# A change to a kernel

A Trainium2 kernel in Tile. Each change is traced through the code before it is run; then its result is given, and at the end why.

## The inputs

From the reference program:

~~~python
D_MODEL = 1024
BATCH = 1
SEQ = 1024
DEPTH = 1
D_MIX = D_MODEL
ATTN_HEADS = 8
ATTN_KV_HEADS = 2
ATTN_HEAD_DIM = 64
ATTN_GROUP = ATTN_HEADS // ATTN_KV_HEADS
WINDOW = 128
BLOCK = 128
N_BUCKETS = 32
MAX_DISTANCE = 128
GDN_HEADS = 4
GDN_HEAD_DIM = 128
CONV_K = 5
CHUNK = 64
N_DIR = 2
D_FF = 4 * D_MODEL
EPS = 1e-6
ATTN_Q = ATTN_HEADS * ATTN_HEAD_DIM
ATTN_KV = ATTN_KV_HEADS * ATTN_HEAD_DIM
GDN_W = GDN_HEADS * GDN_HEAD_DIM
D_IN = ATTN_Q + 2 * ATTN_KV + 4 * GDN_W + 2 * N_DIR * GDN_HEADS
SPLIT_POINTS = (ATTN_Q,
                ATTN_Q + ATTN_KV,
                ATTN_Q + 2 * ATTN_KV,
                ATTN_Q + 2 * ATTN_KV + 3 * GDN_W,
                ATTN_Q + 2 * ATTN_KV + 4 * GDN_W,
                ATTN_Q + 2 * ATTN_KV + 4 * GDN_W + N_DIR * GDN_HEADS)
kernel_name = "hymba_swa_gdn_relu2_encoder"
_drawn_inputs = setup_inputs
def setup_inputs(seed: int = 0) -> dict:
    key = jax.random.key(seed)
    ks = jax.random.split(key, 16)
    nrm = lambda k, shape, scale: jax.random.normal(k, shape, dtype=jnp.float32) * scale
    gain = lambda k, shape: 1.0 + 0.02 * jax.random.normal(k, shape, dtype=jnp.float32)
    dt = jnp.exp(jax.random.uniform(ks[7], (DEPTH, N_DIR, GDN_HEADS), minval=math.log(1e-3), maxval=math.log(1e-1)))
    return {
        "x": nrm(ks[0], (BATCH, SEQ, D_MODEL), 1.0),
        "norm_mix_w": gain(ks[1], (DEPTH, D_MODEL)),
        "w_in": nrm(ks[2], (DEPTH, D_MODEL, D_IN), D_MODEL ** -0.5),
        "rel_bias": nrm(ks[3], (N_BUCKETS, ATTN_HEADS), 0.5),
        "attn_sink": nrm(ks[4], (DEPTH, ATTN_HEADS), 1.0),
        "conv_w": nrm(ks[5], (DEPTH, CONV_K, 3 * GDN_W), CONV_K ** -0.5),
        "gdn_a_log": jnp.log(jax.random.uniform(ks[6], (DEPTH, N_DIR, GDN_HEADS), minval=1.0, maxval=16.0)),
        "gdn_dt_bias": dt + jnp.log(-jnp.expm1(-dt)),
        "gdn_norm_w": gain(ks[8], (DEPTH, GDN_HEAD_DIM)),
        "w_out": nrm(ks[9], (DEPTH, D_MIX, D_MODEL), D_MIX ** -0.5),
        "norm_ffn_w": gain(ks[10], (DEPTH, D_MODEL)),
        "w_ffn_in": nrm(ks[11], (DEPTH, D_MODEL, D_FF), D_MODEL ** -0.5),
        "w_ffn_out": nrm(ks[12], (DEPTH, D_FF, D_MODEL), D_FF ** -0.5),
        "norm_final_w": gain(ks[13], (D_MODEL,)),
    }
def setup_inputs(seed=0):
    import zlib
    import numpy as np
    out = dict(_drawn_inputs(seed))
    spreads = {}
    factors = {'norm_mix_w': 3.943,
     'attn_sink': 64.0,
     'gdn_norm_w': 6.504,
     'norm_ffn_w': 11.493,
     'norm_final_w': 20.031,
     'rel_bias': 3.047}
    for name, (base, spread) in spreads.items():
        noise = np.random.default_rng([zlib.crc32(name.encode()), seed]).standard_normal(out[name].shape)
        drawn = base * np.exp(spread * noise) if base else spread * noise
        out[name] = __import__('jax').numpy.asarray(drawn.astype(out[name].dtype))
    for name, factor in factors.items():
        out[name] = (out[name] * factor).astype(out[name].dtype)
    return out
~~~

## The kernel

This version passes the check below. Parts that the changes do not touch are left out, as marked.

~~~python
import contextlib
import itertools
import numpy as np
import concourse.bass as bass
import concourse.tile as tile
from concourse import mybir
from concourse.masks import make_identity
F32 = mybir.dt.float32
F32R = mybir.dt.float32r
BF16 = mybir.dt.bfloat16
AF = mybir.ActivationFunctionType
ALU = mybir.AluOpType
AX = mybir.AxisListType
P = 128
SEQ = 1024
D = 1024
NT = SEQ // P
NK = D // P
HALF = 512
GH = 4
DFF = 4096
EPS = 1e-6
WINDOW = 128
NBUCKETS = 32
MAXDIST = 128
NEG = -1e30
C_AQ, C_AK, C_AV = 0, 512, 640
C_GQ, C_GK, C_GV, C_Z, C_AB = 768, 1280, 1792, 2304, 2816
SECOND = ("P1", "P2", "P6", "P5", "P7", "P3", "P4")
SECOND_RIGHT = {"P1": "B11", "P2": "B21", "P6": "T2", "P5": "T1", "P7": "T3", "P3": "B22", "P4": "N4"}
# ... lines 31 to 44 left out
def weave(*streams):
    live = [[0.0, i, g, w] for i, (g, w) in enumerate(streams)]
    while live:
        s = min(live, key=lambda e: (e[0], e[1]))
        try:
            v = next(s[2])
            s[0] += v / s[3]
            yield v
        except StopIteration:
            live.remove(s)
def run(gen):
    for _ in gen:
        pass
def chain(*gens):
    for g in gens:
        yield from g
class Block:
    def __init__(self, tc, io):
        self.tc, self.nc, self.io = tc, tc.nc, io
        self.n = 0
    def name(self, tag):
        self.n += 1
        return f"{tag}_{self.n}"
    def buf(self, tag, bufs, shape, dt=F32):
        return self.pool.tile(list(shape), dt, name=self.name(tag), tag=tag, bufs=bufs)
    def pg(self, shape=(P, SEQ), dt=F32):
        return self.buf("pg", 24, shape, dt)
    def dbl(self, shape=(P, 2, SEQ), dt=F32):
        return self.buf("dbl", 2, shape, dt)
    def sc(self, shape=(P, SEQ), dt=F32):
        return self.buf("sc", 4, shape, dt)
    def wr(self, shape=(P, 4, 256), dt=F32):
        return self.buf("wr", 4, shape, dt)
    def wh(self, shape=(P, SEQ), dt=F32R):
        return self.buf("wh", 3, shape, dt)
    def wl(self, shape=(P, SEQ), dt=F32R):
        return self.buf("wl", 3, shape, dt)
    def pt(self, shape=(P, HALF), dt=F32):
        return self.buf("pt", 12, shape, dt)
    def small(self, shape, bufs=12, tag="sm", dt=F32):
        return self.few.tile(list(shape), dt, name=self.name(tag), tag=tag, bufs=bufs)
    def ps(self, tag, shape=(P, HALF)):
        return self.psum.tile(list(shape), F32, name=self.name(tag), tag=tag, bufs=4)
    def split(self, raw, h, l, eng=None):
        nc = self.nc
        a = nc.scalar.copy(out=h, in_=raw)
        b = (eng or nc.gpsimd).tensor_tensor(out=l, in0=raw, in1=h.bitcast(F32), op=ALU.subtract)
        return [a.ins, b.ins]
    def behind(self, instructions):
        stack = contextlib.ExitStack()
        for i in instructions:
            stack.enter_context(self.tc.issue_after(i))
        return stack
    def mm3(self, ps, wh, wl, xh, xl, first, last, onto=False):
        nc = self.nc
        nc.tensor.matmul(ps, wh, xh, start=first, stop=False, skip_group_check=onto)
        nc.tensor.matmul(ps, wh, xl, start=False, stop=False, skip_group_check=onto)
        return nc.tensor.matmul(ps, wl, xh, start=False, stop=last, skip_group_check=onto)
    def setup(self):
        nc, io, c = self.nc, self.io, self.const
        t = lambda name, shape, dt=F32: c.tile(list(shape), dt, name=name)
# ... lines 106 to 125 left out
    def setup2(self):
        nc, io, c = self.nc, self.io, self.const
        t = lambda name, shape, dt=F32: c.tile(list(shape), dt, name=name)
# ... lines 129 to 155 left out
        self.ssk, self.irk, self.rk2 = (self.head.tile([P, GH, NT], F32, name=n) for n in ("ssk", "irk", "rk2"))
        self.ssq = t("ssq", (P, GH, NT))
    def rstd(self, ss, out):
        nc = self.nc
        nc.gpsimd.tensor_scalar(out=ss, in0=ss, scalar1=1.0 / D, scalar2=EPS, op0=ALU.mult, op1=ALU.add)
        nc.gpsimd.tensor_tensor(out=out, in0=ss, in1=self.nhalf_exp[:, :1], op=ALU.pow)
    def load_x(self, t):
        x = self.pg((P, D))
        self.nc.sync.dma_start(out=x, in_=self.io["x"][0, t * P:(t + 1) * P, :])
        return x
    def norm_rows(self, x, dst=None):
        nc = self.nc
        ss, rs = self.small((P, 1)), self.small((P, 1))
        xs = dst if dst is not None else x
        scr = self.pt((P, D), BF16)
        nc.scalar.activation(out=scr, in_=x, func=AF.Square, accum_out=ss)
        self.rstd(ss, rs)
        nc.vector.tensor_scalar(out=xs, in0=x, scalar1=rs, scalar2=None, op0=ALU.mult)
        return xs
    def transpose_row(self, row, i, ps, k):
        self.nc.tensor.transpose(ps[:, i * P:(i + 1) * P], row[:, k * P:(k + 1) * P], self.ident)
    def split_rows(self, ps, w, k, out):
        nc = self.nc
        t = self.pg((P, 2, HALF), F32R)
        nc.scalar.activation(out=t[:, 0], in_=ps, func=AF.Copy, scale=w[:, k:k + 1])
        nc.vector.scalar_tensor_tensor(out=t[:, 1], in0=ps, scalar=w[:, k:k + 1], in1=t[:, 0].bitcast(F32),
                                       op0=ALU.mult, op1=ALU.subtract)
        out.append(t)
    def transpose_split(self, rows, w, pstag, out):
        for k in range(NK):
            ps = self.ps(pstag)
            for i in range(4):
                self.transpose_row(rows[i], i, ps, k)
            self.split_rows(ps, w, k, out)
            yield 0.5
    def transpose_first(self, rows, w, out):
        ps = [self.ps("psA" if k < 4 else "psB") for k in range(NK)]
        for i in range(4):
            for k in range(NK):
                self.transpose_row(rows[i], i, ps[k], k)
        for k in range(NK):
            self.split_rows(ps[k], w, k, out)
    def load_w(self, srcs):
        raws = []
        for kh in range(2):
            raw = self.wr()
            for sl, ap in srcs(kh):
                self.nc.sync.dma_start(out=raw[:, :, sl], in_=ap)
            raws.append(raw)
        return raws
    def w_cols(self, w, c0, n):
        return lambda kh: [(slice(0, n), w[kh * 512:(kh + 1) * 512, c0:c0 + n].rearrange("(k p) c -> p k c", p=P))]
    def split_w(self, raws, view):
        h, l = self.wh((P, NK, P)), self.wl((P, NK, P))
        for kh in range(2):
            self.split(view(raws[kh]), h[:, 4 * kh:4 * kh + 4, :], l[:, 4 * kh:4 * kh + 4, :])
        return h, l
    def gemm(self, ws, xs, pstag):
        ps = self.ps(pstag)
        for k in range(NK):
            self.mm3(ps, ws[0][:, k, :], ws[1][:, k, :], xs[k][:, 0], xs[k][:, 1], k == 0, k == NK - 1)
        return ps
    def pair(self, raws, order=None):
        ws = []
        for half in range(2):
            for i in range(2):
                if half == 0:
                    ws.append(self.split_w(raws, lambda r: r[:, :, i * P:(i + 1) * P]))
                yield i, half, self.gemm(ws[i], self.xt[half], "psA")
    def load_ab(self):
        raw = self.wr((P, NK, 16))
        self.nc.sync.dma_start(out=raw, in_=self.io["w_in"][0, :, C_AB:C_AB + 16].rearrange("(k p) c -> p k c", p=P))
        return raw
    def proj_ab(self, raw):
# ... lines 230 to 239 left out
        for half in range(2):
# ... lines 241 to 246 left out
            yield
        ps = self.ps("psB", (P, NT, 32))
        for c in range(NT):
            nc.tensor.transpose(ps[:, c, :], ab[:, c * P:(c + 1) * P], self.ident[0:32, 0:32])
        abt = self.small((P, NT, 32), bufs=1, tag="abt")
        nc.vector.tensor_copy(out=abt, in_=ps)
        nc.vector.tensor_tensor(out=abt[:, :, 0:16], in0=abt[:, :, 0:16], in1=abt[:, :, 16:32], op=ALU.add)
        self.gates(abt)
    def gates(self, ps):
        nc = self.nc
        c = self.const
        mk = lambda name: c.tile([P, NT, 8], F32, name=name)
        tmp = lambda: self.small((P, NT, 8), bufs=6, tag="gt")
        vt = nc.vector
        bc = lambda a: a.unsqueeze(1).to_broadcast([P, NT, 8])
        u, nb = tmp(), tmp()
        vt.tensor_tensor(out=u, in0=ps[:, :, 0:8], in1=bc(self.dtb), op=ALU.add)
# ... lines 264 to 284 left out
        vt.tensor_scalar(out=g, in0=g, scalar1=-1.0, scalar2=None, op0=ALU.mult)
        gps = self.ps("psB", (P, 2, NT, 8))
        for d in range(2):
            sl = slice(4 * d, 4 * d + 4)
            nc.tensor.matmul(gps[:, 0, :, sl], self.tri[d], g[:, :, sl], start=True, stop=True)
        nc.tensor.matmul(gps[:, 1], self.ones, g, start=True, stop=True)
        gc2 = self.small((P, NT, 8), bufs=1, tag="gc2")
        self.ngc, self.egc, self.negc, self.egl, self.ew = (mk(n) for n in ("ngc", "egc", "negc", "egl", "ew"))
        vt.tensor_copy(out=gc2, in_=gps[:, 0])
# ... lines 294 to 309 left out
        self.grow = c.tile([P, GH, P], BF16, name="grow")
# ... lines 311 to 315 left out
    def conv_silu(self, ct, raw, out):
        nc = self.nc
        acc = self.sc((P, SEQ)) if out is None else out
        w = self.conv[:, ct, :]
        nc.vector.tensor_scalar(out=acc, in0=raw[:, 2:2 + SEQ], scalar1=w[:, 2:3], scalar2=None, op0=ALU.mult)
        for j in (0, 1, 3, 4):
            nc.vector.scalar_tensor_tensor(out=acc, in0=raw[:, j:j + SEQ], scalar=w[:, j:j + 1], in1=acc,
                                           op0=ALU.mult, op1=ALU.add)
        nc.scalar.activation(out=acc, in_=acc, func=AF.Silu)
        return acc
    def proj_conv(self, c0, kind, raws=None):
        nc = self.nc
        for p in range(2):
            if raws is None:
                raws = self.load_w(self.w_cols(self.io["w_in"][0], c0 + 256 * p, 256))
            bufs = []
            for i, half, ps in self.pair(raws):
                if half == 0:
                    raw = self.sc((P, SEQ + P))
                    nc.gpsimd.memset(raw[:, 0:2], 0.0)
                    nc.gpsimd.memset(raw[:, SEQ + 2:SEQ + 4], 0.0)
                    bufs.append(raw)
                raw = bufs[i]
                nc.scalar.copy(out=raw[:, 2 + half * HALF:2 + (half + 1) * HALF], in_=ps)
                yield 5.2
                if half == 1:
                    h = 2 * p + i
                    ct = {"q": 0, "k": 4, "v": 8}[kind] + h
                    if kind == "k":
                        if i == 0:
                            both = self.dbl()
                        out = both[:, i]
                    else:
                        out = None if kind == "v" else self.pg()
                    out = self.conv_silu(ct, raw, out)
                    getattr(self, "head_" + kind)(h, out)
            raws = None
    def transposed(self, src, half, tag="psB"):
        nc = self.nc
        ps = self.ps(tag, (P, 4, P))
        for i in range(4):
            o = half * HALF + i * P
            nc.tensor.transpose(ps[:, i, :], src[:, o:o + P], self.ident)
        return ps
    def sumsq(self, ps, dst):
        scr = self.small((P, P), bufs=2, tag="scr")
        for i in range(4):
            self.nc.scalar.activation(out=scr, in_=ps[:, i, :], func=AF.Square, accum_out=dst[:, i:i + 1])
# ... lines 364 to 381 left out
    def head_q(self, h, out):
        self.qT[h] = out
        self.nc.sync.dma_start(out=self.qtd[h], in_=out)
        for half in range(2):
            ps = self.transposed(out, half)
            self.sumsq(ps, self.ssq[:, h, 4 * half:4 * half + 4])
    def head_v(self, h, out):
        nc = self.nc
        for half in range(2):
            ps = self.transposed(out, half)
            v = self.pt((P, 4, P))
            sl = slice(4 * half, 4 * half + 4)
            nc.vector.tensor_tensor(out=v, in0=ps, in1=self.irk[:, h, sl].unsqueeze(2).to_broadcast([P, 4, P]), op=ALU.mult)
            nc.sync.dma_start(out=self.kvd[sl, :, 1, h, :].rearrange("c t d -> t c d"), in_=v)
    def proj_z(self):
        nc = self.nc
        for p in range(2):
            raws = self.load_w(self.w_cols(self.io["w_in"][0], C_Z + 256 * p, 256))
            for i, half, ps in self.pair(raws):
                z = self.pt()
                nc.scalar.activation(out=z, in_=ps, func=AF.Silu)
                nc.sync.dma_start(out=self.zd[2 * p + i, :, half * HALF:(half + 1) * HALF], in_=z)
                yield 5.2
    def proj_attn(self):
        nc = self.nc
        w = self.io["w_in"][0]
        raws = self.load_w(self.w_cols(w, C_AK, 256))
        lo, up = slice(0, 64), slice(64, 128)
        self.kh, self.kl = [self.pg(dt=F32R) for _ in range(2)], [self.pg(dt=F32R) for _ in range(2)]
        for v, o in enumerate((up, lo)):
            nc.vector.tensor_copy(out=self.kl[v][o, :], in_=self.zero[o, :].to_broadcast([64, SEQ]))
        self.va = self.pg((P, NT, P))
        for i, half, ps in self.pair(raws):
            tok = slice(half * HALF, (half + 1) * HALF)
            t = self.pt()
            nc.vector.tensor_copy(out=t, in_=ps)
            if i == 0:
                swap = self.pt()
                nc.sync.dma_start(out=swap[up, :], in_=t[lo, :])
                nc.sync.dma_start(out=swap[lo, :], in_=t[up, :])
                for v, (r, o) in enumerate(((lo, up), (up, lo))):
                    nc.scalar.copy(out=self.kh[v][r, tok], in_=t[r, :])
                    nc.scalar.copy(out=self.kh[v][o, tok], in_=swap[o, :])
                    nc.gpsimd.tensor_tensor(out=self.kl[v][r, tok], in0=t[r, :], in1=self.kh[v][r, tok].bitcast(F32),
                                            op=ALU.subtract)
            else:
                pv = self.transposed(t, 0)
                nc.vector.tensor_copy(out=self.va[:, 4 * half:4 * half + 4, :], in_=pv)
            yield 5.2
        for kv in range(2):
            raws = self.load_w(self.w_cols(w, C_AQ + 256 * kv, 256))
            for i, half, ps in self.pair(raws):
                q, qh = self.pt(), self.pt(dt=F32R)
                nc.vector.tensor_scalar(out=q, in0=ps, scalar1=0.125, scalar2=None, op0=ALU.mult)
                nc.scalar.copy(out=qh, in_=q)
                nc.gpsimd.tensor_tensor(out=q, in0=q, in1=qh.bitcast(F32), op=ALU.subtract)
                for part, t in enumerate((qh.bitcast(F32), q)):
                    nc.sync.dma_start(out=self.qad[kv, part, i, :, half * HALF:(half + 1) * HALF], in_=t)
                if i == 1 and half == 0:
                    self.qs.append(self.query(0, kv))
                yield 5.2
    def bias_rows(self):
        nc = self.nc
        rb = self.small((NBUCKETS + 1, 8), bufs=1, tag="rb")
        nc.gpsimd.memset(rb[NBUCKETS:NBUCKETS + 1, :], 1.0)
        nc.sync.dma_start(out=rb[0:NBUCKETS, :], in_=self.io["rel_bias"])
        oh = self.pt((NBUCKETS + 1, 512))
        nc.sync.dma_start(out=oh, in_=self.io["onehot"])
        ps = self.ps("psB")
        nc.tensor.matmul(ps[:8, :], rb, oh, start=True, stop=True)
        row = self.pt((8, 512))
        nc.vector.tensor_copy(out=row, in_=ps[:8, :])
        nc.sync.dma_start(out=self.biasd, in_=row.unsqueeze(1).to_broadcast([8, 32, 512]))
    def bias_table(self):
        self.bias = []
        for b in range(4):
            t = self.pg((P, 2, 3 * P))
            for m in range(4):
                src = bass.AP(tensor=self.biasd.tensor,
                              offset=self.biasd.offset + 2 * b * 32 * 512 + P - 1 - 32 * m,
                              ap=[[511, 32], [32 * 512, 2], [1, 3 * P]])
                self.nc.scalar.dma_start(out=t[32 * m:32 * m + 32], in_=src)
            self.bias.append(t)
    def attn_scores(self, n, kv, mx, q, mk):
        nc = self.nc
        lo, hi = max(n - 1, 0), min(n + 2, NT)
        width, boff = (hi - lo) * P, (lo - (n - 1)) * P
        tiles = []
        for gp in range(2):
            s = mk((P, 2, 3 * P))
            for i in range(2):
# ... lines 473 to 478 left out
                nc.vector.tensor_tensor_reduce(out=s[:, i, :width], in0=ps[:, :width],
                                               in1=self.bias[head // 2][:, head % 2, boff:boff + width],
                                               op0=ALU.add, op1=ALU.max, scale=1.0, scalar=-3e38,
                                               accum_out=mx[:, g:g + 1])
            tiles.append(s)
        nm, es, sm = (self.small((P, 4), tag="nm", bufs=12) for _ in range(3))
        ns = self.nsink[:, 4 * kv:4 * kv + 4]
# ... lines 486 to 493 left out
        for g in range(4):
            s = tiles[g // 2][:, g % 2, :width]
            (nc.gpsimd if g == 3 else nc.vector).tensor_scalar(out=s, in0=s, scalar1=sm[:, g:g + 1], scalar2=None,
                                                               op0=ALU.mult)
        return tiles, list(range(lo, hi))
    def attn_transpose(self, tiles, kbs):
        nc = self.nc
        out = []
        for j in range(len(kbs)):
            ps = self.ps("psA", (P, 4, P))
            for g in range(4):
                nc.tensor.transpose(ps[:, g, :], tiles[g // 2][:, g % 2, j * P:(j + 1) * P], self.ident)
            pt = self.pt((P, 4, P))
            nc.scalar.copy(out=pt, in_=ps)
            out.append(pt)
        return out
    def attn_value(self, n, pts, kbs):
        nc = self.nc
        ps = self.ps("psA")
        last = len(kbs) - 1
        for j in range(last, -1, -1):
            for kv in (1, 0):
                nc.tensor.matmul(ps[64 * kv:64 * kv + 64, :], self.va[:, kbs[j], 64 * kv:64 * kv + 64],
                                 pts[kv][j].rearrange("p g q -> p (g q)"), start=j == last, stop=j == 0)
        o = self.pt()
        nc.vector.tensor_copy(out=o, in_=ps)
        nc.sync.dma_start(out=self.mad[n], in_=o)
    def query(self, n, kv):
        q = self.pt((P, 4, P), F32R)
        for part in range(2):
            o = 64 * (kv ^ part)
            src = self.qad[kv, part, :, :, n * P:(n + 1) * P].rearrange("i (g c) t -> c (i g) t", c=64)
            self.nc.sync.dma_start(out=q[o:o + 64].bitcast(F32), in_=src)
        return q
    def attention(self):
        steps = [(n, kv) for n in range(NT) for kv in range(2)]
        qs = self.qs
        open_, pts = [], []
        def close():
            n, kv, tiles, kbs = open_.pop(0)
            pts.append(self.attn_transpose(tiles, kbs))
            yield 1.3
            if kv == 1:
                self.attn_value(n, pts[:], kbs)
                pts.clear()
                yield 2.6
        for i, (n, kv) in enumerate(steps):
            mk = self.pg if i % 3 == 2 else self.wr
            open_.append((n, kv, *self.attn_scores(n, kv, self.small((P, 4), tag="nm", bufs=12), qs.pop(0), mk)))
            if i + 2 < len(steps):
                qs.append(self.query(*steps[i + 2]))
            yield 1.3
            if len(open_) > 2:
                yield from close()
        while open_:
            yield from close()
    def prep(self):
        nc = self.nc
        self.diag = [self.pg((P, 32, 32)) for _ in range(2)]
        for c in range(NT):
            sl = slice(c * P, (c + 1) * P)
            gg, kq = self.ps("psB", (P, GH, P)), self.ps("psB", (P, GH, P))
            for h in range(GH):
                nc.tensor.matmul(gg[:, h, :], self.kT[h][:, sl], self.kT[h][:, sl], start=True, stop=True)
            for h in range(GH):
                nc.tensor.matmul(kq[:, h, :], self.kT[h][:, sl], self.qT[h][:, sl], start=True, stop=True)
            for d in range(2):
                dec, at = self.pt((P, GH, P)), self.pt((P, GH, P))
                rows = self.ps("psB", (P, GH, P))
                i = 2 * c + d
                nc.tensor.matmul(rows, self.selb[:, i:i + 1].to_broadcast([P, P]), self.grow, start=True, stop=False)
                nc.tensor.matmul(rows, self.identb, self.maskb[d].unsqueeze(1).to_broadcast([P, GH, P]),
                                 start=False, stop=True)
                for h in range(GH):
                    i = 4 * d + h
                    nc.scalar.activation(out=dec[:, h, :], in_=rows[:, h, :], func=AF.Exp,
                                         bias=self.ngc[:, c, i:i + 1])
                for h in range(GH):
                    i = 4 * d + h
                    nc.vector.scalar_tensor_tensor(out=at[:, h, :], in0=dec[:, h, :],
                                                   scalar=self.cc[:, c, i:i + 1], in1=gg[:, h, :],
                                                   op0=ALU.mult, op1=ALU.mult)
                for q in range(4):
                    r = slice(32 * q, 32 * q + 32)
                    nc.scalar.copy(out=self.diag[d][r, :, 4 * c:4 * c + 4].rearrange("p i h -> p h i"),
                                   in_=at[r, :, r])
                nc.sync.dma_start(out=self.atd[c, :, d], in_=at)
                nc.vector.tensor_tensor(out=dec, in0=dec, in1=kq, op=ALU.mult)
                nc.sync.dma_start(out=self.pd[c, :, d], in_=dec)
                yield 1.5
    def eliminate(self):
        nc = self.nc
        m, t = self.dbl((P, 2, 32, 32)), self.dbl((P, 2, 32, 32))
        for d in range(2):
            nc.vector.transpose(out=m[:, d].rearrange("p a b -> p b a") if d else m[:, d], in_=self.diag[d])
        nc.gpsimd.memset(t.rearrange("p d a b -> p (d a b)"), 0.0)
        nc.gpsimd.memset(t.rearrange("p d a b -> p d (a b)")[:, :, 0:1024:33], 1.0)
        elim = self.pt((P, 2 * 256))
        yield 1.1
        for k in range(31):
            rr, xx = slice(k + 1, 32), slice(0, k + 1)
            nr, nx = 31 - k, k + 1
            tmp = elim[:, :2 * nr * nx].rearrange("p (d a b) -> p d a b", d=2, a=nr)
            nc.vector.tensor_tensor(out=tmp, in0=m[:, :, rr, k:k + 1].to_broadcast([P, 2, nr, nx]),
                                    in1=t[:, :, k:k + 1, xx].to_broadcast([P, 2, nr, nx]), op=ALU.mult)
            nc.vector.tensor_tensor(out=t[:, :, rr, xx], in0=t[:, :, rr, xx], in1=tmp, op=ALU.subtract)
            yield 0.8
        self.tdiag = t
    def diag_blocks(self):
        nc = self.nc
        for d in range(2):
            a, b = self.sc((P, 32, 32)), self.sc((P, 32, 32))
            nc.vector.transpose(out=b, in_=self.tdiag[:, d])
            nc.vector.transpose(out=a, in_=self.tdiag[:, d].rearrange("p i x -> p x i"))
            self.ct[d], self.ctt[d] = (b, a) if d else (a, b)
            yield 2.4
    def invert(self, tt, steps):
# ... lines 611 to 618 left out
        for i in steps:
# ... lines 620 to 622 left out
            for d in range(2):
                a = both[:, d]
                nc.sync.dma_start(out=a, in_=self.atd[2 * i:2 * i + 2, :, d].rearrange("c p h x -> p c h x"))
                at.append(flat(a))
                mk = {(0, 1): self.wh, (0, 2): self.wl}.get((d, i))
                tt[d][i] = mk((P, 2, GH, P), F32) if mk else self.pg((P, 2, GH, P))
                nc.gpsimd.memset(tt[d][i].rearrange("p c h x -> p (c h x)"), 0.0)
            t = [flat(tt[d][i]) for d in range(2)]
            def diagonal(d):
                for q in range(4):
                    out, src = t[d][blk(q), :, blk(q)], ctt[d][blk(q), :, ns].rearrange("p x n -> p n x")
                    nc.vector.tensor_copy(out=out, in_=src) if d else nc.scalar.copy(out=out, in_=src)
# ... lines 635 to 688 left out
    def scan(self, d, tt, between={}):
        nc = self.nc
        order = range(NT) if d == 0 else range(NT - 1, -1, -1)
        groups = [slice(a, a + 2) for a in range(0, GH, 2)]
        state = None
        for step, c in enumerate(order):
            if step in between:
                yield from between[step]
            if d == 0 and c % 2 == 0:
                self.kc[c // 2], self.qc[c // 2] = self.pg((P, GH, 2 * P)), self.pg((P, GH, 2 * P))
                for t, dr in ((self.kc, self.ktd), (self.qc, self.qtd)):
# ... lines 700 to 704 left out
            sl = slice(c % 2 * P, (c % 2 + 1) * P)
            first, last = step == 0, step == NT - 1
            ta, tb = self.sc((P, 2, GH, P)), self.sc((P, 2, GH, P))
            k, r, new, vn = ta[:, 0], ta[:, 1], tb[:, 1], tb[:, 0]
# ... lines 709 to 714 left out
            def product(g, left, right):
                ps = self.ps("psB", (P, 2, P))
                for h in range(g.start, g.stop):
                    nc.tensor.matmul(ps[:, h - g.start, :], left(h), right[:, h, :], start=True, stop=True)
                return ps
            def heads(g):
                return [(h, h - g.start, 4 * d + h) for h in range(g.start, g.stop)]
            def col(a, g):
                return a[:, c, 4 * d + g.start:4 * d + g.stop].unsqueeze(2).to_broadcast([P, 2, P])
            if not first:
                for g in groups:
                    ps = product(g, lambda h: kT[:, h, sl], state)
# ... lines 727 to 729 left out
            for g in groups:
                ps = product(g, lambda h: tt[c // 2][:, c % 2, h, :], r)
                if not last:
                    nc.vector.tensor_tensor(out=new[:, g], in0=ps, in1=col(self.w2, g), op=ALU.mult)
                nc.vector.tensor_tensor(out=vn[:, g], in0=ps, in1=col(self.cc, g), op=ALU.mult)
            yield 2.2
            if not last:
                for g in groups:
                    ps = product(g, lambda h: k[:, h, :], new)
# ... lines 739 to 745 left out
            for g in groups:
                if not first:
                    ps = product(g, lambda h: qT[:, h, sl], state)
                    for h, j, i in heads(g):
# ... lines 750 to 756 left out
                ps = product(g, lambda h: pmat[:, h, :], vn)
                if d == 0 and first:
                    nc.vector.tensor_copy(out=o[:, g], in_=ps)
                else:
                    nc.vector.tensor_tensor(out=o[:, g], in0=o[:, g], in1=ps, op=ALU.add)
            if not last:
                state = new
            if d == 1:
                self.scanned.add(c)
            yield 2.6
    def load_wout(self, part, ks=range(4)):
        nc = self.nc
        w = self.io["w_out"][0]
        for k in (4 * part + i for i in ks):
            raw = self.pg()
            h, l = (self.wh(), self.wl()) if k < 3 else (self.pg(dt=F32R), self.pg(dt=F32R))
            if k < 4:
                for kv in range(2):
                    r = (4 * kv + k) * 64
                    nc.sync.dma_start(out=raw[64 * kv:64 * kv + 64, :], in_=w[r:r + 64, :])
            else:
                nc.sync.dma_start(out=raw, in_=w[k * P:(k + 1) * P, :])
            nc.scalar.copy(out=h, in_=raw)
            for eng, sl in ((nc.gpsimd, slice(0, 512)), (nc.vector, slice(512, 1024))):
                eng.tensor_tensor(out=l[:, sl], in0=raw[:, sl], in1=h[:, sl].bitcast(F32), op=ALU.subtract)
            self.wo[part][k % 4] = (h, l)
            yield 0.1
    def out_gemm(self, h, mh, ml, wo):
        nc = self.nc
        for nh in range(2):
            sl = slice(nh * HALF, (nh + 1) * HALF)
            ps = self.ps("psA")
            for j, k in enumerate((3, 0, 1, 2)):
                m = self.mm3(ps, mh[:, k, :], ml[:, k, :], wo[k][0][:, sl], wo[k][1][:, sl], j == 0, j == 3)
            self.summing = m.ins
            nc.vector.tensor_tensor(out=h[:, sl], in0=h[:, sl], in1=ps, op=ALU.add)
            yield 2.6
    def out_attn(self):
        while len(self.wo[0]) < 4:
            yield 0.5
        for c in range(NT - 1, -1, -1):
            mix = self.wr((P, 4, P))
            self.nc.sync.dma_start(out=mix, in_=self.mad[c].rearrange("p (g q) -> p g q", g=4))
            mh, ml = self.pt((P, 4, P), F32R), self.pt((P, 4, P), F32R)
            self.split(mix, mh, ml)
            self.h[c] = self.load_x(c)
            yield from self.out_gemm(self.h[c], mh, ml, self.wo[0])
    def out_gdn(self, c):
        nc = self.nc
        mix, zc = self.wr((P, GH, P)), self.wr((P, 2, GH, P))
        nc.sync.dma_start(out=zc[:, 0], in_=self.zd[:, :, c * P:(c + 1) * P].rearrange("h p t -> p h t"))
        o = self.o[c // 2][:, c % 2]
        so, f = self.small((P, GH)), self.small((P, GH))
        scr = self.small((P, P), bufs=2, tag="scr")
        for h in range(GH):
            nc.scalar.activation(out=scr, in_=o[:, h, :], func=AF.Square, accum_out=so[:, h:h + 1])
        s2 = self.sq2[:, :, c]
        nc.vector.tensor_tensor(out=so, in0=so, in1=s2, op=ALU.mult)
        nc.vector.tensor_scalar(out=so, in0=so, scalar1=1.0 / P, scalar2=EPS, op0=ALU.mult, op1=ALU.add)
        nc.vector.reciprocal(out=so, in_=so)
        nc.vector.tensor_tensor(out=so, in0=so, in1=s2, op=ALU.mult)
        nc.gpsimd.tensor_tensor(out=f, in0=so, in1=self.half_exp[:, 0:4], op=ALU.pow)
        nc.vector.tensor_tensor(out=zc[:, 1], in0=o, in1=f.unsqueeze(2).to_broadcast([P, GH, P]), op=ALU.mult)
        ps = self.ps("psA", (P, GH, P))
        with self.tc.issue_after(self.summing):
            for h in range(GH):
                nc.tensor.transpose(ps[:, h, :], zc[:, 1, h, :], self.ident)
        nc.vector.scalar_tensor_tensor(out=mix, in0=ps, scalar=self.w_gdn, in1=zc[:, 0], op0=ALU.mult, op1=ALU.mult)
        mh, ml = self.pt((P, GH, P), F32R), self.pt((P, GH, P), F32R)
        self.split(mix, mh, ml)
        return mh, ml
    def out_all(self, chunks):
        while len(self.wo[1]) < 4:
            yield 0.5
        ready, coming = [], list(chunks)
        for c in chunks:
            while c not in self.scanned:
                yield 0.5
            while coming and coming[0] in self.scanned and len(ready) < (3 if coming[0] else 2):
                ready.append(self.out_gdn(coming.pop(0)))
            if self.summed:
                self.norm_h(self.summed[-1])
            yield from self.out_gemm(self.h[c], *ready.pop(0), self.wo[1])
            self.nc.sync.dma_start(out=self.hd[c], in_=self.h[c])
            self.summed.append(c)
    def out_and_tokens(self, out):
        tokens, blocks = self.tokens_second(), iter((0, 1, 2, 2, 2, 1))
        for v in out:
            yield v
            if v > 1:
                yield from itertools.islice(tokens, next(blocks, 0))
        yield from tokens
    def norm_h(self, c):
        self.rows[c] = self.norm_rows(self.h[c], self.sc((P, D)) if c < 4 else None)
    def norm_half(self, half):
        for c in range(4 * half + 3, 4 * half - 1, -1):
            if c not in self.rows:
                self.norm_h(c)
    def token_block(self, rows, k):
        ps = self.ps("psB")
        with self.tc.issue_after(self.summing):
            for i in range(4):
                self.transpose_row(rows[i], i, ps, k)
        return ps
    def operand(self, name, raw, dve):
        if name == "T2":
            if len(self.X[name]) % 2 == 0:
                self.t2 = self.dbl((P, 2, 2, HALF), F32R)
            t = self.t2[:, len(self.X[name]) % 2]
        else:
            t = self.pg((P, 2, HALF), F32R)
        self.nc.scalar.copy(out=t[:, 0], in_=raw)
        (self.nc.vector if dve else self.nc.gpsimd).tensor_tensor(out=t[:, 1], in0=raw, in1=t[:, 0].bitcast(F32),
                                                                  op=ALU.subtract)
        self.X[name].append(t)
    def tokens_second(self):
        nc = self.nc
        rows = [self.rows[4 + i] for i in range(4)]
        self.b12, self.t3 = [], []
        for k in range(4):
            if k % 2 == 0:
                both = self.dbl((P, 2, 2, HALF))
            b12, t3 = both[:, k % 2, 0], both[:, k % 2, 1]
            ps = self.token_block(rows, k)
            nc.scalar.activation(out=b12, in_=ps, func=AF.Copy, scale=self.w_ffn[:, k:k + 1])
            yield 0.5
            ps = self.token_block(rows, 4 + k)
            self.split_rows(ps, self.w_ffn, 4 + k, self.X["B22"])
            nc.vector.scalar_tensor_tensor(out=t3, in0=ps, scalar=self.w_ffn[:, 4 + k:5 + k], in1=b12, op0=ALU.mult,
                                           op1=ALU.subtract)
            if k:
                self.operand("T3", self.t3[k - 1], k % 2)
            self.b12.append(b12)
            self.t3.append(t3)
            yield 0.5
        self.operand("T3", self.t3[3], 0)
    def tokens_first(self):
# ... lines 894 to 897 left out
        for k in range(4):
            ps = self.token_block(rows, k)
            self.split_rows(ps, w, k, self.X["B11"])
            t2.append(self.pt())
            n1.append(self.pt())
            nc.vector.scalar_tensor_tensor(out=t2[k], in0=ps, scalar=w[:, k:k + 1], in1=self.t3[k], op0=ALU.mult,
                                           op1=ALU.add)
# ... lines 905 to 909 left out
        for k in range(4):
            ps = self.token_block(rows, 4 + k)
            self.split_rows(ps, w, 4 + k, self.X["B21"])
            n4.append(self.pt())
            nc.vector.scalar_tensor_tensor(out=n4[k], in0=ps, scalar=w[:, 4 + k:5 + k], in1=t2[k], op0=ALU.mult,
                                           op1=ALU.subtract)
# ... lines 916 to 921 left out
    def load_w1(self, g):
        return self.load_w(self.w_cols(self.io["w_ffn_in"][0], 256 * g, 256))
    PRODUCTS = {"P1": ("A11", "B11", "wh"), "P2": ("A12", "B21", "wl"), "P6": ("S2", "T2", "sc"),
                "P5": ("S1", "N1", "sc"), "P7": ("S3", "T3", "wh"), "P3": ("S4", "B22", "wl"),
                "P4": ("A22", "N4", "sc")}
    def columns(self, raws, early=0):
# ... lines 928 to 930 left out
        def take(*names):
            for p in names:
                src, _, tag = self.PRODUCTS[p]
                t = getattr(self, tag)((P, 2, 4, P), F32R)
                ops["split"] = self.split(a[src], t[:, 0], t[:, 1])
                ops[p] = t
# ... lines 937 to 952 left out
        take("P6", "P5", "P7", "P3", "P4")
        ops["split"].append(s4.ins)
        return ops
    def product(self, ps, ops, p, first=True):
        x, o = self.X[self.PRODUCTS[p][1]], ops[p]
        for k in range(4):
            self.mm3(ps, o[:, 0, k], o[:, 1, k], x[k][:, 0], x[k][:, 1], first and k == 0, k == 3, not first)
    def add_to(self, in0, in1, out=None):
        out = in1 if out is None else out
        self.nc.vector.tensor_tensor(out=out, in0=in0, in1=in1, op=ALU.add)
        return out
    def copied(self, ps):
        t = self.pt()
        self.nc.scalar.copy(out=t, in_=ps)
        return t
    def act(self, c):
        self.nc.scalar.activation(out=c, in_=c, func=AF.Relu)
        self.nc.scalar.activation(out=c, in_=c, func=AF.Square)
        return c
    def keep(self, g, p, t):
        self.nc.scalar.dma_start(out=self.sd[g, SECOND.index(p)], in_=t)
    def early(self, ops):
        d, c = self.ps("psA"), self.ps("psA")
        self.product(d, ops, "P7")
        yield 2.8
        x7 = self.copied(d)
        self.product(c, ops, "P3")
        yield 2.8
        ops["early"] = d, c, x7
# ... lines 982 to 1024 left out
    def load_second(self, n, part):
        out = []
        for k in range(4):
            t = (self.wr if part == 0 else (self.wh, self.wl, self.sc, self.sc)[k])((P, 2, HALF), F32)
            f = (2 * (4 * n + k) + part) * P
            self.nc.sync.dma_start(out=t, in_=self.io["w_ffn_out"][0, f:f + P, :].rearrange("p (h c) -> p h c", h=2))
            out.append({f"B{part + 1}{h + 1}": t[:, h] for h in range(2)})
        return out
    def second_operands(self, n, w2, p):
        nc, v = self.nc, self.nc.vector
        left, right = [], []
        for k in range(4):
# ... lines 1037 to 1040 left out
            v.tensor_tensor(out=s[:, 1], in0=raw, in1=s[:, 0].bitcast(F32), op=ALU.subtract)
            left.append(s)
        for k in range(4):
            b = w2[k]
# ... lines 1045 to 1054 left out
            self.split(b[SECOND_RIGHT[p]], t[:, 0], t[:, 1])
            right.append(t)
        return left, right
    def load_h(self, half, side):
        sl = slice(side * HALF, (side + 1) * HALF)
        for t in range(4 * half, 4 * half + 4):
            self.nc.sync.dma_start(out=self.h[t][:, sl], in_=self.hd[t][:, sl])
    def second_products(self, n, p, left, right, banks, last):
# ... lines 1063 to 1066 left out
        for i in range(4):
            ps = banks[bank, i] = self.ps(tag) if tag else banks[bank, i]
            tk = slice(i * P, (i + 1) * P)
            for k in range(4):
                self.mm3(ps, left[k][:, 0, tk], left[k][:, 1, tk], right[k][:, 0], right[k][:, 1],
                         tag is not None and k == 0, k == 3, tag is None)
            u2 = self.u2[i // 2][:, i % 2]
            if p == "P6" and n == 0:
                nc.scalar.copy(out=u2, in_=ps)
                continue
            dst = {"P1": self.h[i][:, lo], "P2": self.h[i][:, lo], "P6": u2, "P5": self.h[4 + i][:, hi],
                   "P7": self.h[4 + i][:, hi], "P3": self.h[i][:, hi], "P4": self.h[4 + i][:, lo]}[p]
            if p == "P4" and last and i == 3:
                self.finish_last(7, ps)
                continue
            nc.vector.tensor_tensor(out=dst, in0=dst, in1=ps, op=ALU.add)
            if last and p == "P6":
                for d in (self.h[i][:, hi], self.h[4 + i][:, hi], self.h[4 + i][:, lo]):
                    nc.gpsimd.tensor_tensor(out=d, in0=d, in1=u2, op=ALU.add)
            if last and p in ("P3", "P4"):
                self.finish(i if p == "P3" else 4 + i)
    def finish_last(self, t, ps):
# ... lines 1089 to 1104 left out
    def finish(self, t):
        nc = self.nc
        ss, rs = self.small((P, 1)), self.small((P, 1))
        scr = self.pt((P, D), BF16)
        nc.scalar.activation(out=scr, in_=self.h[t], func=AF.Square, accum_out=ss)
        self.rstd(ss, rs)
        o = self.wr((P, D))
        nc.vector.scalar_tensor_tensor(out=o, in0=self.h[t], scalar=rs, in1=self.w_fin, op0=ALU.mult, op1=ALU.mult)
        nc.sync.dma_start(out=self.io["out"][0, t * P:(t + 1) * P, :], in_=o)
    def build(self):
        tc, nc = self.tc, self.nc
        with (
            tc.tile_pool(name="head", bufs=1) as self.head,
            tc.tile_pool(name="pool", bufs=1) as self.pool,
            tc.tile_pool(name="const", bufs=1) as self.const,
            tc.tile_pool(name="few", bufs=1) as self.few,
            tc.tile_pool(name="psum", bufs=1, space=bass.MemoryType.PSUM) as self.psum,
            tc.tile_pool(name="dram", bufs=1, space=bass.MemoryType.DRAM) as dram,
        ):
            d = lambda name, shape: dram.tile(list(shape), F32, name=name)
            self.biasd = d("biasd", (8, 32, 512))[:]
            self.hd, self.sd = d("hd", (NT, P, D))[:], d("sd", (DFF // 256, 7, P, HALF))[:]
            self.gcd = dram.tile([3, 64, P], BF16, name="gcd")[:]
            self.zd, self.mad = d("zd", (GH, P, SEQ))[:], d("mad", (NT, P, HALF))[:]
            self.qad = d("qad", (2, 2, 2, P, SEQ))[:]
            self.ktd, self.qtd = d("ktd", (GH, P, SEQ))[:], d("qtd", (GH, P, SEQ))[:]
            self.kvd = d("kvd", (NT, P, 2, GH, P))[:]
            self.pd, self.atd = d("pd", (NT, P, 2, GH, P))[:], d("atd", (NT, P, 2, GH, P))[:]
            self.phases()
    def phases(self):
        nc = self.nc
        w = self.io["w_in"][0]
        self.setup()
        xs = [self.load_x(t) for t in range(4)]
        raw_ab = self.load_ab()
        raw_k = self.load_w(self.w_cols(w, C_GK, 256))
        xs += [self.load_x(t) for t in range(4, NT)]
        self.setup2()
        self.kT, self.qT, self.o, self.h = ([None] * NT for _ in range(4))
        self.xt = []
        ab, k = self.proj_ab(raw_ab), self.proj_conv(C_GK, "k", raw_k)
        for half in range(2):
            rows = [self.norm_rows(xs[4 * half + i]) for i in range(4)]
            self.xt.append([])
            if half == 0:
                self.transpose_first(rows, self.w_mix, self.xt[half])
                next(ab)
            else:
                run(weave((itertools.islice(k, 2), 10.4),
                          (self.transpose_split(rows, self.w_mix, "psB", self.xt[half]), 4.0)))
                next(ab)
        run(ab)
        run(k)
        run(self.proj_conv(C_GQ, "q"))
        self.sq2 = self.const.tile([P, GH, NT], F32, name="sq2")
        nc.vector.tensor_scalar(out=self.sq2, in0=self.ssq, scalar1=EPS, scalar2=float(P), op0=ALU.add, op1=ALU.mult)
        nc.vector.reciprocal(out=self.sq2, in_=self.sq2)
        self.bias_rows()
        tt = [[None] * 4, [None] * 4]
        self.ct, self.ctt = [None, None], [None, None]
        self.kc, self.qc = [None] * 4, [None] * 4
        self.qs = []
        self.wo, self.hnt, self.scanned, self.summed, self.rows = [{}, {}], [None, None], set(), [], {}
        run(weave((chain(self.proj_conv(C_GV, "v"), self.proj_z(), self.proj_attn()), 145.0),
                  (chain(self.prep(), self.eliminate(), self.diag_blocks(), self.invert(tt, (0, 1))), 100.0)))
        self.bias_table()
        self.X = {n: [] for n in ("B11", "B21", "B22", "N1", "T2", "T3", "N4")}
        cols, rest = {}, {}
        def output():
            yield from self.attention()
            yield from self.out_attn()
            cols[0], rest[0] = self.columns(self.load_w1(0), 1)
            out = self.out_all(range(NT - 1, -1, -1))
            while len(self.summed) < 4:
                yield next(out)
            yield from self.out_and_tokens(out)
        w_attn = {3: self.load_wout(0, (0,)), 5: self.load_wout(0, (1,)), 7: self.load_wout(0, (3,))}
        w_gdn = {1: self.load_wout(1, (0,)), 2: self.load_wout(1, (1, 2)), 4: self.load_wout(1, (3,))}
        run(weave((output(), 100.0),
                  (chain(self.invert(tt, (2, 3)), self.scan(0, tt[0], w_attn), self.load_wout(0, (2,)),
                         self.scan(1, tt[1], w_gdn)), 95.0)))
        ng = DFF // 256
        self.norm_half(0)
        cols[1], rest[1] = self.columns(self.load_w1(1), 2)
        run(weave((chain(self.early(cols[0]), self.early(cols[1])), 10.0), (self.tokens_first(), 12.0)))
        rest[0]("P6", "P5", "P4")
        steps = [(n, p) for n in range(ng // 4) for p in SECOND]
        ops, banks, w2 = {}, {}, {}
        def prepare(i):
            n, p = steps[i]
            if p == "P1" and n:
                w2[n] = self.load_second(n, 0)
                for a, b in zip(w2[n], self.load_second(n, 1)):
                    a.update(b)
            ops[i] = self.second_operands(n, w2[n], p)
        def prepare_behind(i):
            with self.behind(last_split):
                prepare(i)
        def after_p6():
            both = [self.dbl((P, 2, D)) for _ in range(2)]
            self.h[0:4] = [both[i // 2][:, i % 2] for i in range(4)]
            self.load_h(0, 0)
            for a, b in zip(w2[0], self.load_second(0, 1)):
                a.update(b)
        def after_p3():
            self.h[4:8] = [self.pg((P, D)) for _ in range(4)]
            self.u2 = [self.pg((P, 2, HALF)) for _ in range(2)]
            prepare_behind(1)
        for g in range(ng):
# ... lines 1214 to 1218 left out
            else:
                w2[0] = self.load_second(0, 0)
                last_split = cols[g]["split"]
                then = {"P2": lambda: prepare_behind(0), "P6": after_p6, "P3": after_p3}
            self.pair_products(g, cols.pop(g), then)
        for i, (n, p) in enumerate(steps):
            if 0 < i and i + 1 < len(steps):
                (prepare_behind if n == 0 else prepare)(i + 1)
            if 0 < i < 4:
                self.load_h(*((1, 1), (0, 1), (1, 0))[i - 1])
            last = n == ng // 4 - 1
            if last and p == "P1":
                self.w_fin = self.wl((P, D), F32)
                nc.sync.dma_start(out=self.w_fin, in_=self.io["norm_final_w"].unsqueeze(0).to_broadcast([P, D]))
            self.second_products(n, p, *ops.pop(i), banks, last)
_INS = ["x", "norm_mix_w", "w_in", "rel_bias", "attn_sink", "conv_w", "gdn_a_log", "gdn_dt_bias", "gdn_norm_w", "w_out",
        "norm_ffn_w", "w_ffn_in", "w_ffn_out", "norm_final_w"]
def kernel(**inputs):
    import concourse.bacc as bacc
    from concourse.bass_utils import run_bass_kernel_spmd
    nc = bacc.Bacc("TRN2", target_bir_lowering=False, num_devices=1)
    arrays = {f"in_{n}": np.ascontiguousarray(inputs[n]) for n in _INS}
    arrays["in_onehot"] = bucket_onehot()
    io = {n[3:]: nc.dram_tensor(n, a.shape, mybir.dt.from_np(a.dtype), kind="ExternalInput").ap()
          for n, a in arrays.items()}
    io["out"] = nc.dram_tensor("out", (1, SEQ, D), F32, kind="ExternalOutput").ap()
# ... lines 1245 to 1249 left out
~~~

## The check

Each version is built for the chip and then run in the instruction-level simulator with its race detector on. The run must end, and the outputs must be finite and agree with the reference within bounds. A version can fail by a data race, a semaphore race, a deadlock, NaN or inf, wrong values, a read of memory that it has not written, or a refusal by the build. The simulator fills memory that was never written with NaN and refuses most reads of bytes that still belong to an earlier tile. Tile gives a tile its slot at its first write; tiles of one tag take their slots in the order in which the code first writes them, while other ready work may be reordered; a deadlock over slots is found when the kernel is built. The race detector takes semaphore waits and drains, with what follows from them, as order. Queue order serves between TensorE's matmuls and transposes, except in the row-tile case below; on another engine it does not order a compute instruction's write after an earlier compute instruction's read, whatever the distance. It also counts as data races, when nothing orders them, two engines on one PSUM bank and 32-partition quadrant, reads included; two matmuls from different row tiles of one tiling mode into one bank and quadrant; and two Pool instructions in which different Q7 cores both read or both write the same 16 partitions, the cores being counted from each operand's start partition. A wait on an engine's compute instruction covers its earlier compute instructions. Most reads of SBUF or PSUM bytes last written under another tensor's name are refused, padding included.

## Change 1, to the kernel above

~~~diff
--- before.py
+++ after.py
@@ -801,9 +801,15 @@
             self.split(mix, mh, ml)
             self.h[c] = self.load_x(c)
             yield from self.out_gemm(self.h[c], mh, ml, self.wo[0])
-    def out_gdn(self, c):
-        nc = self.nc
-        mix, zc = self.wr((P, GH, P)), self.wr((P, 2, GH, P))
+            if c in (2, 0):
+                while self.coming[0] not in self.scanned:
+                    yield 0.5
+                self.scaled.append(self.out_scaled(self.coming.pop(0)))
+            if c == 1:
+                self.ready.append(self.out_gated(*self.scaled.pop(0)))
+    def out_scaled(self, c):
+        nc = self.nc
+        zc = self.wr((P, 2, GH, P))
         nc.sync.dma_start(out=zc[:, 0], in_=self.zd[:, :, c * P:(c + 1) * P].rearrange("h p t -> p h t"))
         o = self.o[c // 2][:, c % 2]
         so, f = self.small((P, GH)), self.small((P, GH))
@@ -817,6 +823,10 @@
         nc.vector.tensor_tensor(out=so, in0=so, in1=s2, op=ALU.mult)
         nc.gpsimd.tensor_tensor(out=f, in0=so, in1=self.half_exp[:, 0:4], op=ALU.pow)
         nc.vector.tensor_tensor(out=zc[:, 1], in0=o, in1=f.unsqueeze(2).to_broadcast([P, GH, P]), op=ALU.mult)
+        return c, zc
+    def out_gated(self, c, zc):
+        nc = self.nc
+        mix = zc[:, 1]
         ps = self.ps("psA", (P, GH, P))
         with self.tc.issue_after(self.summing):
             for h in range(GH):
@@ -828,15 +838,16 @@
     def out_all(self, chunks):
         while len(self.wo[1]) < 4:
             yield 0.5
-        ready, coming = [], list(chunks)
         for c in chunks:
-            while c not in self.scanned:
-                yield 0.5
-            while coming and coming[0] in self.scanned and len(ready) < (3 if coming[0] else 2):
-                ready.append(self.out_gdn(coming.pop(0)))
+            while self.coming and c - self.coming[0] < 3:
+                while self.coming[0] not in self.scanned:
+                    yield 0.5
+                self.scaled.append(self.out_scaled(self.coming.pop(0)))
+            while self.scaled and c - self.scaled[0][0] < 2:
+                self.ready.append(self.out_gated(*self.scaled.pop(0)))
             if self.summed:
                 self.norm_h(self.summed[-1])
-            yield from self.out_gemm(self.h[c], *ready.pop(0), self.wo[1])
+            yield from self.out_gemm(self.h[c], *self.ready.pop(0), self.wo[1])
             self.nc.sync.dma_start(out=self.hd[c], in_=self.h[c])
             self.summed.append(c)
     def out_and_tokens(self, out):
@@ -1165,6 +1176,7 @@
         self.kc, self.qc = [None] * 4, [None] * 4
         self.qs = []
         self.wo, self.hnt, self.scanned, self.summed, self.rows = [{}, {}], [None, None], set(), [], {}
+        self.scaled, self.ready, self.coming = [], [], list(range(NT - 1, -1, -1))
         run(weave((chain(self.proj_conv(C_GV, "v"), self.proj_z(), self.proj_attn()), 145.0),
                   (chain(self.prep(), self.eliminate(), self.diag_blocks(), self.invert(tt, (0, 1))), 100.0)))
         self.bias_table()
~~~

### Trace

1. Hunks.
 - `out_attn`: after the gemm of c = 2 and c = 0 it calls `out_scaled` (tags wr, sm, scr). After c = 1 it calls `out_gated` (psA, pt).
 - `out_gdn` is split in two. The separate wr tile `mix` goes, and `mix = zc[:, 1]` reuses half of `zc`.
 - `out_all`: the lists become attributes, with look-ahead rules `c - coming[0] < 3` and `c - scaled[0][0] < 2`.
 - `phases`: initialises `scaled`, `ready`, `coming`.

2. List order by hand. `coming` = [7,6,5,4,3,2,1,0].
 - `out_attn`, c = 2: pops 7, so scaled = [7]. c = 1: gates 7, so ready = [7] and scaled = []. c = 0: pops 6, so scaled = [6].
 - `out_all`, c = 7: 7-5 = 2 < 3, so 5 is scaled; 7-4 = 3 stops. Gate: 7-6 = 1 < 2 gates 6; 7-5 = 2 stops. ready = [7,6], and the gemm takes 7.
 - c = 6: scales 4, gates 5, ready = [6,5], takes 6.
 - c = 3: scales 1, gates 2, takes 3. c = 2: scales 0, gates 1, takes 2.
 - c = 1: `coming` is empty; 1-0 = 1 gates 0; takes 1. c = 0: takes 0.
 Every `self.ready.pop(0)` matches `self.h[c]`, and no pop meets an empty list.

3. Can the Python waits spin for ever? `while self.coming[0] not in self.scanned: yield 0.5` raises the output stream's progress, so `weave` turns to the scan stream. That stream runs `self.scan(1, tt[1], w_gdn)`, which tests nothing that the output stream sets. It adds 7 first and 0 last, in the order of `coming`. If it ends, all eight are in the set. The loops end.

4. Initialisation. `self.scaled, self.ready, self.coming` are set before the `weave` that runs `output()`. `self.summing` is set by `self.summing = m.ins` in `out_gemm` at c = 7, well before the first `out_gated` after c = 1. `zd` was written in `proj_z` in the previous weave, `sq2` before that, and `self.o[3]` by both scans once 7 is in `scanned`. `w_gdn` and `half_exp` are made in left-out setup lines, which the old code read too and which run before any of this. No read precedes its writer.

5. The aliasing of `mix` with `zc[:, 1]`. The four transposes read `zc[:, 1, h, :]` and write `ps`. Then `scalar_tensor_tensor(out=mix, in0=ps, in1=zc[:, 0])` overwrites those bytes. Does the VectorE write overtake a TensorE read? It reads all of `ps`, so it waits for all four transposes, and Tile also records the write-after-read on `zc`. A transpose whose output is complete has read its input. The second half is no input of this instruction, so no element is overwritten before being used. `mix` and `in1` are SBUF with the same start partition; only `ps` is from PSUM, within the one-PSUM-input rule of the Trainium skill's PSUM page.

6. `split(mix, mh, ml)` gets an access pattern [P, 4, P] rather than a tile. ScalarE copies it to F32R and GpSimd subtracts in SBUF. `raw` is only passed as an input operand; `bitcast` is called on `h`, still a tile. Shapes agree with the former ones. GpSimd touches no PSUM here.

7. wr slots, 4 of them, each 4096 bytes; `zc` is 2·4·128·4 = 4096. First writes in code order: mix2, zc7, mix1, [gate 7], mix0, zc6, rawA, rawB, zc5, [gate 6], zc4, [gate 5], zc3 and so on.
 The two raws of `load_w1(0)` must be taken as held until `rest[0]("P6", "P5", "P4")`, since that closure still splits blocks of them. Then zc6 + rawA + rawB + zc5 = 4, which fits. zc4 needs zc6's slot, whose last reader is the split in gate 6, emitted earlier in the code and not dependent on zc4. zc3 needs zc5, gated at c = 6 before it. Two live `zc` is the maximum.
 At mix0 then zc6: mix2 and mix1 end with their splits, and zc7 ends with gate 7. rawA and rawB therefore find slots.

8. Could `columns` take further wr tiles while zc6 is live? Its body is partly left out. Yet `columns(self.load_w1(1), 2)` runs while raws 0 and raws 1 hold all four wr slots, so that call leaves no room for another. For the call with 1 the printed code is the same function; zc6's gate depends on psA, pt and scan work and not on a later wr tile. No cycle is visible.

9. pt slots, 12. Gate 7's mh and ml live across the c = 0 gemm and `columns`: 2 + 2. In `out_all`, ready holds at most two pairs plus the pair of the running gemm; the old limit allowed three ready pairs. Pressure falls in the steady part.

10. psA, 4 banks. Gate 7 takes one after gemm 1's two; it is freed by the VectorE multiply. The producers (scan step for chunk 7, using psB) do not wait on a psA tile. `issue_after(self.summing)` adds an edge from an earlier TensorE instruction, so the graph stays forward. Each tile owns its bank, so VectorE's read and a later TensorE write are separated by Tile.

11. sc slots, 4. `norm_h` uses `self.sc` for c < 4, and rows 3 to 0 are kept until the tokens; scan needs ta, tb plus the earlier tb. Is a row written before scan is finished? `norm_h(3)` is called at c = 2, after the wait that chunk 0 (2-0 = 2 < 3) is scanned. So every scan sc tile precedes it in the code. That closes better than the old rule, which waited only for chunk c.

12. `out_and_tokens`: the first token block needs rows 4 to 7. `norm_h(4)` runs at c = 3 before its gemm, and the first `v > 1` draws 0 blocks. Whether the value that ends `while len(self.summed) < 4` is 0.5 or 2.6, the rows exist when `tokens` starts. The pg and dbl tiles of the tokens come after scan has emitted chunk 1 at least, mostly after all of it. The scan lines 709-714 are left out, so its pg use cannot be counted; the order moves toward scan first.

13. sm and scr: `so`, `f` are 2 of 12, ended by the multiply into `zc[:, 1]`; scr has two slots and no later reader. Numerics are unchanged: same operations, same order per chunk.

14. Weighing. The riskiest access is the in-place write of `zc[:, 1]`, closed by `in0=ps` with Tile's tracking. The riskiest resource is wr at c = 7, exactly full, closed by gate 6 standing before zc4. What remains is unseen pg and pt use in `columns` and `scan`. The forecast is a pass.

Verdict before the run: it passes the check (chance of passing: 88 in 100).

### Result

The version passed the check. It also gave the right result on a Trainium2 chip.

## Why change 1 passed

A near version deadlocked:

~~~text
DeadlockException: Deadlock detected!
Tile wr_1019_5618 (needed by I-5624, InstTensorScalarPtr from kernel.py::834) is waiting for a slot of tag 'wr' of pool 'pool' (bufs=4); all of that tag's slots are held by wr_1004_5567, wr_1008_5582, wr_1009_5584, wr_1015_5603.
If the tiles on a line above must be live at the same time, raise bufs= for their tag or give some of them another tag.
  line 1257, in kernel: with tile.TileContext(nc, schedule_with_timeline_sim=True) as tc:
~~~

From that version to this one:

~~~diff
--- before.py
+++ after.py
@@ -827,5 +827,5 @@
     def out_gated(self, c, zc):
         nc = self.nc
-        mix = self.wr((P, GH, P))
+        mix = zc[:, 1]
         ps = self.ps("psA", (P, GH, P))
         with self.tc.issue_after(self.summing):
~~~

The `wr` tag has four slots, and the tightest point is the first trip of `out_all`, c = 7. `out_scaled` for chunk 6 has run at the end of `out_attn`. `self.load_w1(0)` then takes two raws, which the later `rest[0]("P6", "P5", "P4")` still needs (the body of `columns` is partly left out). The look-ahead `c - self.coming[0] < 3` next takes `zc` for chunk 5. All four slots are held when `out_gated` runs for chunk 6.

It can finish because `mix = zc[:, 1]` asks for no fifth slot. Its split then ends chunk 6's tile, and chunk 4 can take that slot. The overwrite is sound: `in0=ps` makes the multiply wait for the four transposes that read `zc[:, 1]`, and `in1` is the other half.

The near version had `mix = self.wr((P, GH, P))`. Its message has an `InstTensorScalarPtr` needing wr_1019_5618, with wr_1004_5567, wr_1008_5582, wr_1009_5584 and wr_1015_5603 as holders. These are likely chunk 6's `zc`, the two raws and chunk 5's `zc`. That multiply reads `zc[:, 0]`, so the first holder could be released only after the instruction that waited for a slot. The deciding rule, four slots with a tile held until its last access, read or write, fits the code's `bufs` and the message.

The trace in hindsight. The forecast was right. Step 7 decided it: zc6, rawA, rawB and zc5 make exactly four. Step 8 supplied the other half, that chunk 6's gate does "not" depend "on a later wr tile", and step 5 closed the in-place write. Recounting gives the same pop order, at most two live `zc`, two ready pairs, and chunk 0 scanned before `norm_h(3)`.

Steps 7 and 8 rested on the partly left-out `columns`, and step 12 on the partly left-out `scan`. The pass settles the build's doubts over slots of `wr`, `pg`, `pt` and `sc`, and the chip run gave the right result.

To carry over. When a helper is split into an early and a late half so that tiles are taken ahead, fill the tag's slots at the fullest trip and check that the late half, which alone releases the oldest tile, needs no new slot of that tag.
